# A change to a kernel

A Trainium2 kernel in raw Bass. Each change is traced through the code before it is run; then its result is given, and at the end why.

## The inputs

From the reference program:

~~~python
D_MODEL = 1024
BATCH = 1
SEQ = 256
DEPTH = 2
HEAD_DIM = 64
ROPE_THETA = 10000.0
A_Q_HEADS = 8
A_KV_HEADS = 2
A_WINDOW = 128
A_BLOCK = 128
B_Q_HEADS = 8
B_Q_RANK = 256
B_IDX_HEADS = 8
B_IDX_DIM = HEAD_DIM
B_TOPK_MAX = 256
B_QBLOCK = 128
C_HEADS = 16
C_BLOCK = 256
C_TOPK = 3
C_QCHUNK = 16
D_FF = 4 * D_MODEL
N_EVEN = (DEPTH + 1) // 2
N_ODD = DEPTH // 2
DN_ALPHA = (2 * DEPTH) ** 0.25
DN_BETA = (8 * DEPTH) ** -0.25
LN_EPS = 1e-5
RMS_EPS = 1e-6
AB_WIDTHS = (A_Q_HEADS * HEAD_DIM, A_KV_HEADS * HEAD_DIM, A_KV_HEADS * HEAD_DIM,
             B_Q_RANK, HEAD_DIM, HEAD_DIM, B_IDX_DIM, B_IDX_HEADS)
AB_IN_WIDTH = sum(AB_WIDTHS)
AB_MIX_WIDTH = (A_Q_HEADS + B_Q_HEADS) * HEAD_DIM
C_WIDTH = C_HEADS * HEAD_DIM
N_A_LAYERS = DEPTH // 2
N_B_LAYERS = DEPTH - N_A_LAYERS
HGRN_EXPAND = 128
HGRN_HEADS = D_MODEL // HGRN_EXPAND
HGRN_DK = HGRN_EXPAND
HGRN_DV = D_MODEL // HGRN_HEADS
HGRN_CHUNK = 64
MLA_HEADS = 16
MLA_NOPE = 128
MLA_ROPE = 64
MLA_V = 128
def setup_inputs(seed=0):
    out = dict(first_inputs(seed))
    for name, value in second_inputs(seed + 1).items():
        if name != "x":
            out[name + "_2"] = value
    return out
def setup_inputs(seed=0):
    import zlib
    import numpy as np
    out = dict(_drawn_inputs(seed))
    spreads = {}
    factors = {'ab_q_norm': 8.0,
     'ab_sinks': 6.295,
     'hgrn_norm_2': 3.351,
     'hgrn_g_norm_2': 4.693,
     'mla_norm_2': 8.0,
     'mla_q_norm_2': 8.0,
     'kv_in_norm_2': 8.0,
     'kv_norm_2': 8.0,
     'final_norm_2': 8.807,
     'mlp_norm_2': 4.258}
    for name, (base, spread) in spreads.items():
        noise = np.random.default_rng([zlib.crc32(name.encode()), seed]).standard_normal(out[name].shape)
        drawn = base * np.exp(spread * noise) if base else spread * noise
        out[name] = __import__('jax').numpy.asarray(drawn.astype(out[name].dtype))
    for name, factor in factors.items():
        out[name] = (out[name] * factor).astype(out[name].dtype)
    return out
~~~

## The kernel

This version passes the check below. Parts that the changes do not touch are left out, as marked.

~~~python
# ... lines 1 to 3 stand in the diff
D = 1024
SEQ = 256
P = 128
TT = SEQ // P
KT = D // P
HD = 64
D_FF = 4 * D
HEADS_A, KV_A, HEADS_B, HEADS_C = 8, 2, 8, 16
TOPK = min(256, SEQ // 4)
IDX_HEADS = 8
HG_HEADS = 8
MLA_HEADS, NOPE, ROPE = 16, 128, 64
RANK = 256
ALPHA = (2 * 2) ** 0.25
LN_EPS, RMS_EPS = 1e-5, 1e-6
# ... lines 19 to 37 left out
    _at += _n
NCOLS = _at
LEVELS = 8
N_CONST = 4 + LEVELS
TWO_PI = 6.283185307179586
PI_BELOW = 3.1415925
# ... lines 44 to 50 stand in the diff
        out.append(math.floor(x / step) * step)
        x -= out[-1]
    return out + [x]
TWO_PI_PARTS = _parts(TWO_PI, 8, 4)
HTF = 0
ADAW = HTF + 2048
ADAC = ADAW + 3 * D
GATE = ADAC + 3 * D
SCR = GATE + D
ARENA = SCR + 7424
START_BUFS = 4
# ... lines 62 to 64 left out
def two_block_kernel(nc, stream, ada_w, ada_b, x, x_t, pos, cols, ln_g, ln_b, sinks, g_norm, final_norm,
# ... lines 66 to 71 left out
    with ctx:
        def sb(name, shape, dt=f32):
            return ctx.enter_context(nc.sbuf_tensor(name, shape, dt))
        def sem(name):
            return ctx.enter_context(nc.semaphore(name))
# ... lines 77 to 79 left out
        X = sb("X", [P, TT, D])
        hT_hi = sb("hT_hi", [P, KT, SEQ], f32r)
        hT_lo = sb("hT_lo", [P, KT, SEQ], f32r)
        R = sb("R", [P, 2, KT, SEQ], f32r)
        A = sb("A", [P, ARENA])
# ... lines 85 to 91 left out
        cosT = sb("cosT", [P, SEQ])
        sinT = sb("sinT", [P, SEQ])
        vec = sb("vec", [P, NCOLS])
        silu_c = sb("silu_c", [P, KT])
        zero8 = sb("zero8", [P, KT])
        sc_c = sb("sc_c", [P, KT])
        bi_c = sb("bi_c", [P, KT])
        tmp_c = sb("tmp_c", [P, 4, KT])
        rc = sb("rc", [P, 2])
        sink_r = sb("sink_r", [P, HEADS_A])
        lb_c = sb("lb_c", [P, 2, KT])
# ... lines 103 to 109 stand in the diff
        B = [ctx.enter_context(nc.psum_tensor(f"bank{i}", [P, 512], f32)) for i in range(8)]
        def arena(at, *shape):
            n = 1
            for s in shape:
                n *= s
# ... lines 115 to 120 left out
        hTf = arena(HTF, KT, SEQ)
        cT_f = arena(HTF + 1024, 2, SEQ)
        ada_acc, gate_r = arena(ADAC, 3 * D), arena(GATE, D)
        ANGLES = SCR + 6 * D
        START_CONSTS = HTF + 3 * 512
        gate_bufs = [((0, 2), X[:, :, :].rearrange("p t d -> p (t d)")), ((2, 5), arena(ADAW, 3 * D)),
# ... lines 127 to 132 left out
        N = arena(SCR, TT, D)
# ... lines 134 to 138 left out
        AB_QK = SCR
# ... lines 140 to 142 left out
        AB_TMP = AB_IX + 768
        TURNED = HTF + 1536
        AB_SCORE = AB_TMP + 1024
        AB_MASK = AB_SCORE + 384
        C_V, C_QK = SCR, SCR + 2048
        C_TMP = C_QK + 4096
        H_Q, H_K, H_F, H_V, H_G, H_ST = 0, 2048, 4096, 6144, 8192, 10240
        H_S01 = H_ST + 2048
        H_TMP = H_S01 + 1024
        H_GN = H_TMP + 2048
        H_E = H_GN + P
        L_QN, L_KN, L_QR, L_KR, L_V = 2048, 6144, 10240, 12288, 12544
# ... lines 155 to 165 left out
        ld_start = [sem(f"ld_start{i}") for i in range(START_BUFS)]
        (hi_done, lo_done, unit_done, fill_done, fill_read, u_ready, v_step, y_done, y_read, rstd_ready,
         n_ready, pair_turned, pair_f, pair_ready, x_ready) = map(sem, (
            "hi_done", "lo_done", "unit_done", "fill_done", "fill_read", "u_ready", "v_step", "y_done", "y_read",
            "rstd_ready", "n_ready", "pair_turned", "pair_f", "pair_ready", "x_ready"))
        ld_adas = [sem(f"ld_ada{i}") for i in range(3)]
        (ld_const, ld_row, ld_gate, ld_level, ld_bias, ld_sink, ld_vec, ld_pos, ld_x, ld_xt, ld_gn, ld_rope2, ld_fn) = map(sem, (
            "ld_const", "ld_row", "ld_gate", "ld_level", "ld_bias", "ld_sink", "ld_vec", "ld_pos", "ld_x", "ld_xt", "ld_gn", "ld_rope2",
            "ld_fn"))
        (consts_ready, c_exp, ang_ready, trig_done, ada_used, gate_used, acc_zero, ada_col, col_ready, gate_ps, gate_read, turn_f,
         turn_ps, roped, s_done, max_done, exp_done, t_done, pt_done, pv_done, o_done) = map(sem, (
# ... lines 177 to 186 stand in the diff
            pp = A[:, HTF + 384 * (n % 2):][:, 0:384], A[:, HTF + 768 + 384 * (n % 2):][:, 0:384]
            if n < 8:
                kv = n // (HEADS_A // KV_A)
                return dict(qk=[(tile_at(AB_QK, n // 2), tile_at(AB_QK, 4 + kv), 64 * (n % 2), HD)],
                            v=[A[:, AB_TOK + 256 * t + 64 * kv:][:, 0:64] for t in range(TT)], dv=HD, mask="band",
                            scale=HD ** -0.5, sink=n, o=tile_at(AB_QK, n // 2), oc=64 * (n % 2), pp=pp,
                            units=(AB + 1, AB + 2, AB + 5 + n // 4))
            if n < 16:
                h = n - 8
                return dict(qk=[(tile_at(AB_QK, 8 + h // 2), tile_at(AB_QK, 6), 64 * (h % 2), HD)],
                            v=[A[:, AB_TOK + 256 * t + 128:][:, 0:64] for t in range(TT)], dv=HD, mask="chosen",
                            scale=HD ** -0.5, sink=None, o=tile_at(AB_QK, 8 + h // 2), oc=64 * (h % 2), pp=pp,
                            units=(AB + 1, AB + 3, AB + 4))
            if n < 32:
                h = n - 16
                q, k = 4 * (h // 4) + (h % 4) // 2, 4 * (h // 4) + 2 + (h % 4) // 2
                return dict(qk=[(tile_at(C_QK, q), tile_at(C_QK, k), 64 * (h % 2), HD)],
                            v=[A[:, C_V + D * t + 64 * h:][:, 0:64] for t in range(TT)], dv=HD, mask="causal",
                            scale=HD ** -0.5, sink=None, o=tile_at(C_QK, q), oc=64 * (h % 2), pp=pp,
                            units=(CU + h // 4, CU + 4 + 2 * (h // 4), CU + 5 + 2 * (h // 4)))
            h = n - 32
            return dict(qk=[(tile_at(L_QN, h), tile_at(L_KN, h), 0, NOPE),
                            (tile_at(L_QR, h // 2), tile_at(L_KR, 0), 64 * (h % 2), ROPE)],
                        v=[A[:, L_V + 2 * D * t + 128 * h:][:, 0:128] for t in range(TT)], dv=128, mask="causal",
                        scale=(NOPE + ROPE) ** -0.5, sink=None, o=tile_at(L_QN, h), oc=0, pp=pp,
                        units=(ML + 1, ML + 4) + ((ML + 3, ML + 5, ML + 6) if h < 8 else (ML + 7, ML + 8, ML + 9)))
        O_TILES = {"ab": [tile_at(AB_QK, j) for j in (0, 1, 2, 3, 8, 9, 10, 11)],
# ... lines 214 to 227 left out
        def downs(u0, groups, after=None):
# ... lines 229 to 233 left out
        def ab_steps():
# ... lines 235 to 241 left out
            rope = lambda tile: [("rope", AB_TMP, TURNED, AB_QK + 256 * tile, 512)]
# ... lines 243 to 262 left out
        def c_steps():
# ... lines 264 to 268 left out
            rope = lambda j: [("rope", C_TMP, TURNED, C_QK + 512 * j, 512)]
# ... lines 270 to 336 left out
        def bound(b, what, last_unit, sb_, second=None, lead=()):
# ... lines 338 to 344 left out
        STEPS += bound(3, "lnrms", M1 + 31, own("hgrn"), lead=(HG, HG + 1)) + hg_steps()
        STEPS += bound(4, "rms", HG + 19, own("mlp")) + [("mlp", 2, M2, None)]
        STEPS += bound(5, "rms", M2 + 31, own("kv_in"), own("mla"), lead=(ML,)) + mla_steps()
# ... lines 348 to 356 left out
        def _(sp):
            def load(u, s):
                sp.dma_start(raw[:, s, :], stream[u]).then_inc(raw_full[s], 16)
            def load_start(k):
                if k >= START_BUFS:
                    sp.wait_ge(ada_used, adas_before(0, k - START_BUFS + 1))
                sp.dma_start(START_BUF(A, k), ada_w[0, k, :, 0:2 * D]).then_inc(ld_start[k % START_BUFS], 16)
            sp.dma_start(vec[:, :], cols).then_inc(ld_vec, 16)
            sp.dma_start(rc[:, :], rope_cols).then_inc(ld_pos, 16)
            sp.dma_start(A[:, ANGLES:ANGLES + SEQ].bitcast(mybir.dt.int32), pos.partition_broadcast(P)).then_inc(ld_pos, 16)
# ... lines 367 to 378 stand in the diff
            load(3, 3)
            for (k0, k1), buf in gate_bufs[:-1]:
                sp.dma_start(buf.rearrange("p (k n) -> p k n", n=D),
                             ada_w[0, k0:k1, :, 2 * D:3 * D].rearrange("k p n -> p k n")).then_inc(ld_gate, 16)
            with sp.Fori(1, UNITS // SLOTS) as i:
                for s in range(SLOTS):
                    sp.wait_ge(lo_done, SLOTS * i + (s + 1 - SLOTS))
                    load(SLOTS * i + s, s)
            for u in range(UNITS // SLOTS * SLOTS, UNITS):
                sp.wait_ge(lo_done, u + 1 - SLOTS)
                load(u, u % SLOTS)
            for t in range(TT):
                sp.wait_ge(out_ready, t + 1)
                sp.dma_start(out[t * P:(t + 1) * P, :], N[:, t, :]).then_inc(stored, 16)
            sp.wait_ge(stored, 16 * TT)
        @block.gpsimd
        def _(pool):
            def split(u, s):
                pool.wait_ge(hi_done, u + 1)
                pool.tensor_tensor(w_lo[:, s, :], raw[:, s, :], w_hi[:, s, :], ALU.subtract).then_inc(lo_done, 1)
            with pool.Fori(0, UNITS // SLOTS) as i:
                for s in range(SLOTS):
                    split(SLOTS * i + s, s)
            for u in range(UNITS // SLOTS * SLOTS, UNITS):
# ... lines 403 to 409 stand in the diff
            led = set()
            def claim(b):
                if b in held:
                    pe.wait_ge(*held[b])
            def weights(u):
# ... lines 415 to 423 left out
            def fill(u, part, parts, form, src, reader):
# ... lines 425 to 429 left out
                if u not in led:
# ... lines 431 to 433 left out
                    if u:
                        pe.wait_ge(pair_ready, made[src])
# ... lines 436 to 462 left out
            def lead(units):
                for t in range(TT):
                    if t == 1:
                        groups(1)
                    for i, u in enumerate(units):
# ... lines 468 to 472 left out
                        for k in range(KT):
                            if i == 0 and k % 4 == 0:
                                pe.wait_ge(pair_ready, n["pair"] - 1 + k // 4)
# ... lines 476 to 491 left out
            def down_last(u, rows_, wait_second):
                w = [parts_of(u + i, 2) for i in range(2)]
                for i, t, h in [(0, 0, 0), (0, 0, 1), (1, 0, 0), (1, 0, 1), (0, 1, 0), (1, 1, 0), (0, 1, 1), (1, 1, 1)]:
                    if (i, t, h) == (1, 0, 0):
                        wait_second()
                    c = slice(512 * h, 512 * h + 512)
                    for k in range(2):
                        m = mm3(B[4 + 2 * t + h][:, :], rows_[i][0][:, k, P * t:P * t + P], rows_[i][1][:, k, P * t:P * t + P],
                                w[i][0][:, k, c], w[i][1][:, k, c], False, i == 1 and k == 1)
                    if t == 1 and h == 1:
                        m.then_inc(unit_done, 1)
                    elif i == 1:
                        m.then_inc(y_done, 1)
            def group(b, tiles, out=None):
                claim(b)
                for i, tile in enumerate(tiles):
                    m = pe.transpose(B[b][:, P * i:P * i + P], tile, ident[:, :])
                n["pair"] += 1
                m.then_inc(pair_turned, 1)
# ... lines 511 to 519 stand in the diff
                for u in h["units"]:
                    pe.wait_ge(*ready[(u, max(part for u_, part in ready if u_ == u))])
                if k >= 2:
                    pe.wait_ge(exp_done, k - 1)
                for t in range(TT):
                    o = bank[:, 0:128] if t == 0 else bank[:, 128:384]
                    for i, (q, kk, off, w) in enumerate(h["qk"]):
                        pe.matmul(o, q[off:off + w, P * t:P * t + P], kk[off:off + w, 0:P * (t + 1)], start=i == 0,
                                  stop=False, skip_group_check=True)
                    if h["mask"] == "chosen":
# ... lines 530 to 611 left out
            for step in STEPS:
# ... lines 613 to 673 left out
                elif kind == "turn":
                    name, j = a
                    tiles = O_TILES[name]
# ... lines 677 to 680 left out
                elif kind in ("down", "last"):
                    u, g = a[0], a[1]
                    if kind == "down" and a[2]:
                        if n["y"]:
                            pe.wait_ge(y_read, n["y"])
                        pe.wait_ge(gate_read, n["gates"])
                        if n["turned"] == "hg":
                            pe.wait_ge(ho_read, TT)
# ... lines 689 to 695 left out
                    if kind == "down":
                        weights(u)
                        pe.wait_ge(pair_ready, made[(names[g // 4], g % 4)])
                        down(u, u % SLOTS, *rows_of(g), a[2])
                    else:
                        weights(u + 1)
                        pe.wait_ge(pair_ready, made[(names[g[1] // 4], g[1] % 4)])
                        down_last(u, [rows_of(g_) for g_ in g], lambda: None)
                elif kind == "bound":
                    b, what, _, _, second, units = a
                    n["y"] += 2 * TT
# ... lines 707 to 712 stand in the diff
                        elif b < 3:
                            gate()
                        if not units:
                            groups(1)
                        made["h"] = n["pair"]
                elif kind == "mlp":
                    mlp(a[0], a[1])
                elif kind == "level":
                    l = a[0]
                    for g in range(2):
                        if l == 0:
                            pe.wait_ge(silu_done, 8)
                            if g == 0 and n["y"]:
                                pe.wait_ge(y_read, n["y"])
                        elif l < LEVELS:
                            pe.wait_ge(lv_used, 2 * (l - 1) + g + 1)
# ... lines 729 to 737 left out
                        m.then_inc(lv_ps, 1)
# ... lines 739 to 764 left out
        def _(act):
# ... lines 766 to 776 left out
            def turned(b, j, scale, bias):
                t = j // 2 % 2
                n["pair"] += 1
                act.wait_ge(pair_turned, n["pair"] - 4)
                for i in range(4):
                    k = 4 * (j % 2) + i
                    ins = act.activation(hTf[:, k, P * t:P * t + P], B[b][:, P * i:P * i + P], ACT.Identity,
                                         scale=scale[:, k:k + 1], bias=bias[:, k:k + 1])
                ins.then_inc(pair_f, 1)
            def normalise(t, rms):
# ... lines 787 to 793 stand in the diff
                src = ada_w[s, k + i] if isinstance(i, int) else ada_w[s, i + k]
                act.dma_start(ada_part(part), src[:, D * part:D * part + D]).then_inc(ld_adas[part], 16)
            def ada_begin(s):
                act.wait_ge(acc_zero, s + 2)
                act.dma_start(ada_acc[0:1, :], ada_b[s:s + 1, :]).then_inc(ld_bias, 16)
# ... lines 799 to 801 left out
            def mlp(m, u0, s_ada):
                f0 = n["fill"]
                def relu(k, kp, u):
# ... lines 805 to 807 left out
                    act.activation(u_f[:, kp, :], B[(f0 + kp) % 2][:, :], ACT.Relu).then_inc(fill_read, 1)
# ... lines 809 to 823 left out
                for k in (PAIRS - 2, PAIRS - 1):
                    relu(k, k % 2, T_unit(u0, k))
                    ahead(T_unit(u0, k))
                    if k < PAIRS - 1:
                        ahead(D_unit(u0, k - 1))
                        if s_ada:
                            for part in range(3):
                                load_ada(s_ada, KT - 1, part)
                n["fill"] += PAIRS
            act.dma_start(sink_r[:, :], sinks.partition_broadcast(P)).then_inc(ld_sink, 16)
            act.wait_ge(ld_vec, 16)
            act.activation(silu_c[:, :], vec[:, 0:KT], ACT.Exp, scale=-1.0).then_inc(c_exp, 1)
# ... lines 836 to 842 stand in the diff
            for step in STEPS:
                kind, a = step[0], step[1:]
                if kind == "finish" and a[0] == 0:
                    act.wait_ge(ld_xt, 16)
                    act.wait_ge(col_ready, 1)
                    for j in range(4):
                        for k in (2 * j, 2 * j + 1):
                            ins = act.activation(hTf[:, k, :], hTf[:, k, :], ACT.Identity, scale=sc_c[:, k:k + 1],
                                                 bias=bi_c[:, k:k + 1])
                        ins.then_inc(pair_f, 1)
                    n["pair"] = 4
                    act.wait_ge(pair_ready, 4)
                    (k0, _), buf = gate_bufs[-1]
                    act.dma_start(buf, ada_w[0, k0, :, 2 * D:3 * D]).then_inc(ld_gate, 16)
                elif kind == "angles":
                    act.wait_ge(ang_ready, 1)
                    for i, dst in enumerate((sinT, cosT)):
                        ins = act.activation(dst[:, :], arena(ANGLES + SEQ * (2 + i), SEQ), ACT.Sin)
                    ins.then_inc(trig_done, 1)
                elif kind in ("gate", "gate0"):
                    act.wait_ge(gate_ps, n["gates"] + 1)
                    act.wait_ge(y_read, 4 * n["gates"]) if n["gates"] else None
                    for h in range(2):
                        ins = act.activation(gate_r[:, 512 * h:512 * h + 512], B[4 + h][:, :], ACT.Identity,
                                             bias=ones[:, 0:1])
                    ins.then_inc(gate_read, 1)
# ... lines 869 to 909 left out
                elif kind == "turn2":
# ... lines 911 to 913 left out
                    for k in range(2):
                        ins = act.activation(cT_f[:, k, :], B[3][:, 256 * k:256 * k + 256], ACT.Identity,
                                             scale=vec[:, a[1] + k:a[1] + k + 1], bias=zero8[:, 0:1])
# ... lines 917 to 931 left out
                elif kind == "head":
                    k, first, last = a
                    if k < last:
# ... lines 935 to 941 left out
                        act.activation(pb[:, 0:128], bank[:, 0:128], ACT.Exp, bias=nb[:, k % 4, 0:1], scale=h["scale"],
                                       accum_out=sm[:, k % 4, 0:1])
                        if h["sink"] is not None:
                            act.activation(sk[:, k % 4, :], nb[:, k % 4, :], ACT.Exp,
                                           bias=sink_r[:, h["sink"]:h["sink"] + 1])
                        act.activation(pb[:, 128:384], bank[:, 128:384], ACT.Exp, bias=nb[:, k % 4, 1:2],
                                       scale=h["scale"], accum_out=sm[:, k % 4, 1:2]).then_inc(exp_done, 1)
                    if first <= k - 2 < last:
# ... lines 950 to 952 left out
                        act.activation(head(k - 2)["pp"][1], B[6][:, 0:384], ACT.Copy).then_inc(pt_done, 1)
                elif kind == "turn":
                    name, j = a
                    n["pair"] += 1
                    if j >= 2:
                        act.wait_ge(pair_ready, n["pair"] - 2)
                    elif j == 0:
                        act.wait_ge(pair_ready, n["pair"] - 1)
                        act.wait_ge(roped, n["rope"])
                    act.wait_ge(pair_turned, n["pair"] - 4)
                    at = STAGE[name][j % 2]
                    act.activation(A[:, at:at + 512], B[j][:, :], ACT.Copy).then_inc(pair_f, 1)
                elif kind == "rows":
                    act.wait_ge(pair_turned, n["pair"] - 4)
                    if n["x"]:
                        act.wait_ge(x_ready, TT * n["x"])
# ... lines 969 to 971 left out
                elif kind == "final_row":
                    act.wait_ge(pair_turned, n["pair"] - 4)
                    act.dma_start(rows[:, 0, :], final_norm.partition_broadcast(P)).then_inc(ld_fn, 16)
                elif kind == "down":
                    ahead(a[0])
                elif kind == "bound":
                    b, what, last_unit, scales, second, _ = a
# ... lines 979 to 1000 stand in the diff
                        n["x"] += 1
                    if debug is not None:
                        act.wait_ge(x_dbg, a[0] + 1)
                        act.dma_start(debug[a[0]].rearrange("(t p) d -> p t d", p=P), X[:, :, :]).then_inc(dumped, 16)
                        act.wait_ge(dumped, 16 * (a[0] + 1))
                elif kind == "mlp":
                    mlp(a[0], a[1], a[2])
                elif kind == "hg_start":
                    act.wait_ge(pair_ready, n["pair"])
# ... lines 1010 to 1013 left out
                    act.wait_ge(lb_in, 1)
                    act.activation(tmp_c[:, 2, :], tmp_c[:, 0, :], ACT.Exp)
                    act.activation(tmp_c[:, 3, :], tmp_c[:, 1, :], ACT.Exp).then_inc(lb_exp, 1)
                elif kind == "level" and a[0] == LEVELS:
                    for g in range(2):
                        act.wait_ge(lv_ps, 2 * LEVELS + g + 1)
                        act.activation(A[:, H_S01 + 512 * g:H_S01 + 512 * g + 512], B[6 + g][:, :],
                                       ACT.Copy).then_inc(s01_done, 1)
                elif kind == "hg_out":
                    t = a[0]
                    act.wait_ge(ho_ps, t + 1)
                    if t == 0:
                        act.wait_ge(lv_used, 2 * LEVELS)
                    else:
                        act.wait_ge(ho_read, t)
                    for i in range(2):
                        ins = act.activation(A[:, H_TMP + 512 * i:][:, 0:512], B[4 + 2 * t + i][:, :], ACT.Square)
                    ins.then_inc(ho_sq, 1)
                elif kind == "turn_tile":
                    t = a[0]
                    for j in range(2):
                        n["pair"] += 1
                        act.wait_ge(pair_turned, n["pair"] - 4)
                        act.activation(hTf[:, 4 * j:4 * j + 4, P * t:P * t + P],
# ... lines 1038 to 1044 stand in the diff
                v.wait_ge(v_step, n["step"])
            def mark(ins):
                n["step"] += 1
# ... lines 1048 to 1066 stand in the diff
                                                in1=mv[:, t, 1:2], op0=ALU.mult, op1=ALU.add))
                    link(v.tensor_scalar(ve[:, t:t + 1], ve[:, t:t + 1], RMS_EPS, None, ALU.add))
                else:
                    link(v.tensor_scalar(ve[:, t:t + 1], mv[:, t, 1:2], LN_EPS, None, ALU.add))
            def row_root(t, rms):
                link(v.bn_aggr(mv[:, t, :], bn[:, t, :, :]))
                variance(t, rms)
                ins = inverse_root(t, 1)
                if not rms:
                    link(ins)
# ... lines 1077 to 1082 stand in the diff
                link(v.tensor_copy(hi, f))
                v.tensor_tensor(lo, f, hi, ALU.subtract).then_inc(pair_ready, 1)
            def split_tile(t, hi, lo):
                for j in range(2):
                    c = slice(4 * j, 4 * j + 4)
                    split(hTf[:, c, P * t:P * t + P], hi[:, c, P * t:P * t + P], lo[:, c, P * t:P * t + P])
            def ada(s, k, part):
                c = slice(D * part, D * part + D)
                if s == 0 and part == 0:
                    v.wait_ge(ld_start[k % START_BUFS], 16 * (k // START_BUFS + 1))
# ... lines 1093 to 1099 stand in the diff
                v.scalar_tensor_tensor(out=ada_acc[:, c], in0=w, scalar=silu_c[:, k:k + 1], in1=ada_acc[:, c],
                                       op0=ALU.mult, op1=ALU.add).then_inc(ada_used, 1)
            def mlp(m, u0, s_ada):
                p0, st = n["plain"], n["step"]
                def square(k, kp, step, u_free):
                    v.wait_ge(fill_read, k + (p0 + 1))
                    v.tensor_tensor(u_f[:, kp, :], u_f[:, kp, :], u_f[:, kp, :], ALU.mult).then_inc(v_step, 1)
                    v.wait_ge(v_step, step + 1)
                    if u_free is not None:
                        v.wait_ge(unit_done, u_free + 1)
                    v.tensor_copy(u_hi[kp], two(u_f[:, kp, :])).then_inc(v_step, 1)
                    v.wait_ge(v_step, step + 2)
                    v.tensor_tensor(u_lo[kp], two(u_f[:, kp, :]), u_hi[kp], ALU.subtract).then_inc(u_ready, 1)
                square(0, 0, st, None)
# ... lines 1114 to 1120 stand in the diff
                        if s_ada and j == 0:
                            for part in range(3):
                                c = slice(D * part, D * part + D)
                                v.wait_ge(ld_adas[part], 16 * i + 16 * (KT * (s_ada - 1) + 1))
                                v.wait_ge(ada_used, 3 * i + adas_before(s_ada))
                                v.scalar_tensor_tensor(out=ada_acc[:, c], in0=ada_part(part),
                                                       scalar=silu_c[:, bass.ds(i, 1)], in1=ada_acc[:, c],
                                                       op0=ALU.mult, op1=ALU.add).then_inc(ada_used, 1)
                st += 4 + 4 * LOOPS
                for k in (PAIRS - 2, PAIRS - 1):
                    square(k, k % 2, st, D_unit(u0, k - 2))
# ... lines 1132 to 1147 left out
            for i, dst in ((0, ident), (1, perm), (0, ident_b), (2, causal_b), (3, band_b)):
                ins = v.tensor_copy(dst[:, :], cst[:, i, :])
# ... lines 1150 to 1172 left out
            def finish(s):
# ... lines 1174 to 1178 left out
                else:
# ... lines 1180 to 1184 left out
                    v.tensor_tensor(bi_c[:, :], tmp_c[:, 1, :], shift, ALU.add).then_inc(col_ready, 1)
            for step in STEPS:
                kind, a = step[0], step[1:]
                if kind == "finish":
                    if a[0] == 0:
                        finish(0)
                        for j in range(4):
                            c = slice(2 * j, 2 * j + 2)
                            split(hTf[:, c, :], hT_hi[:, c, :], hT_lo[:, c, :])
# ... lines 1194 to 1200 stand in the diff
                        v.wait_ge(gate_used, k + 1)
                elif kind in ("gate", "gate0"):
                    n["gates"] += 1
                    v.wait_ge(gate_ps, n["gates"])
                    if n["gates"] in (1, 3):
                        zero_acc()
                elif kind == "fill":
                    u, part, parts, form, src, reader, dst = a
                    n["plain"] += reader == "plain"
                    if reader == "plain":
                        n["u"][u] = n["plain"]
                    if reader in ("silu", "forget", "gate"):
# ... lines 1213 to 1215 left out
                        v.wait_ge(e_done, n["e"])
                        link(v.tensor_scalar(e, e, 1.0, None, ALU.add))
                        link(v.reciprocal(e, e))
                        if reader == "silu":
                            v.tensor_tensor(dst, dst, e, ALU.mult).then_inc(silu_done, 1)
                        elif reader == "gate":
# ... lines 1222 to 1226 left out
                            v.tensor_tensor(g4, g4, gb, ALU.mult).then_inc(silu_done, 1)
# ... lines 1228 to 1272 left out
                elif kind == "index":
# ... lines 1274 to 1279 left out
                    for t in range(TT):
                        c = slice(128 * t, 128 + 256 * t)
                        r = A[:, AB_IX + 384 * (h % 2):][:, 0:384][:, c]
                        if h == 0:
                            ins = v.tensor_scalar(score[:, c], r, iw[:, t, h:h + 1], None, ALU.mult)
                        else:
                            ins = v.scalar_tensor_tensor(out=score[:, c], in0=r, scalar=iw[:, t, h:h + 1],
# ... lines 1287 to 1301 left out
                elif kind == "chosen":
                    link(v.tensor_scalar(chosen_b[:, :], score, TAKEN / 2, NEG, ALU.is_gt, ALU.mult))
                    for t in range(TT):
                        c = slice(256 * t, 256 * t + P)
                        ins = v.tensor_tensor(chosen_b[:, c], chosen_b[:, c], causal_b[:, :], ALU.min)
# ... lines 1307 to 1317 left out
                            link(v.tensor_scalar(mx[:, k % 4, :], mx[:, k % 4, :], h["scale"], None, ALU.mult))
# ... lines 1319 to 1322 left out
                            v.tensor_scalar(nb[:, k % 4, :], mx[:, k % 4, :], -h["scale"], None,
                                            ALU.mult).then_inc(max_done, 1)
# ... lines 1325 to 1339 left out
                elif kind == "bound":
                    b, what, last_unit, _, second, _ = a
                    if b == 0:
                        v.wait_ge(ld_x, 16)
                    def residual(t):
                        for h in range(2):
# ... lines 1346 to 1349 left out
                            y, c = B[4 + 2 * t + h], slice(512 * h, 512 * h + 512)
                            if b < 4:
                                ins = v.tensor_tensor(N[:, t, c], y[:, :], gate_r[:, c], ALU.mult)
                            else:
                                ins = v.tensor_tensor(X[:, t, c], y[:, :], X[:, t, c], ALU.add)
                            ins.then_inc(y_read, 1)
                            n["y"] += 1
                            v.wait_ge(y_read, n["y"])
# ... lines 1358 to 1364 stand in the diff
                            v.wait_ge(ld_row, 32 * n["row"])
                        link(v.tensor_tensor(X[:, t, :], N[:, t, :], rows[:, 0, :], ALU.mult))
                        v.tensor_tensor(X[:, t, :], X[:, t, :], rows[:, 1, :], ALU.add).then_inc(x_ready, 1)
                        n["x"] += 1
                        v.wait_ge(x_ready, n["x"])
# ... lines 1370 to 1379 stand in the diff
                        normalised()
# ... lines 1381 to 1407 stand in the diff
                    elif what != "final":
                        n["n"] += TT
                    if debug is not None:
                        v.sem_inc(x_dbg, 1)
                elif kind == "mlp":
                    mlp(a[0], a[1], a[2])
                elif kind == "hg_start":
# ... lines 1415 to 1419 left out
                    v.tensor_tensor(tmp_c[:, 1, :], l1, tmp_c[:, 2, :], ALU.subtract).then_inc(lb_in, 1)
                    v.wait_ge(lb_exp, 1)
# ... lines 1422 to 1425 left out
                elif kind == "level":
# ... lines 1427 to 1432 left out
                    for g in range(2):
                        v.wait_ge(lv_ps, 2 * l + g + 1)
# ... lines 1435 to 1458 left out
                elif kind == "hg_out":
# ... lines 1460 to 1462 left out
                    sq = A[:, H_TMP:H_TMP + 1024].rearrange("p (h v) -> p h v", h=HG_HEADS)
# ... lines 1464 to 1469 left out
                    for i in range(2):
                        rb = rstd[:, 8 * t + 4 * i:8 * t + 4 * i + 4].unsqueeze(2).to_broadcast([P, 4, P])
                        ins = v.tensor_tensor(o[:, 4 * i:4 * i + 4, :], ps[i], rb, ALU.mult)
# ... lines 1473 to 1561 left out
~~~

## The check

Each version is built for the chip and then run in the instruction-level simulator with its race detector on. The run must end, and the outputs must be finite and agree with the reference within bounds. A version can fail by a data race, a semaphore race, a deadlock, NaN or inf, wrong values, a read of memory that it has not written, or a refusal by the build. The simulator fills memory that was never written with NaN and refuses most reads of bytes that still belong to an earlier tile.

## Change 1, to the kernel above

~~~diff
--- before.py
+++ after.py
@@ -1,3 +1,4 @@
+import math
 import concourse.bass as bass
 from concourse import mybir
 from contextlib import ExitStack
@@ -44,7 +45,6 @@
 GUESS = 1597463007.0
 ROUNDER = 1.5 * 2.0 ** 23
 def _parts(x, bits, n):
-    import math
     out = []
     for _ in range(n - 1):
         step = 2.0 ** (math.floor(math.log2(abs(x))) - bits + 1)
@@ -103,7 +103,8 @@
         bn = sb("bn", [P, TT, 2, 6])
         mv = sb("mv", [P, TT, 2])
         ve = sb("ve", [P, 16])
-        nw = sb("nw", [P, 2, 16])
+        nw = sb("nw", [P, 1, 16])
+        ss = sb("ss", [P, TT, 2])
         nmr = sb("nmr", [P, TT])
         rstd = sb("rstd", [P, 16])
         mx, nb, sm, sk, ri = (sb(x_, [P, 4, 2]) for x_ in ("mx", "nb", "sm", "sk", "ri"))
@@ -177,10 +178,10 @@
             "consts_ready", "c_exp", "ang_ready", "trig_done", "ada_used", "gate_used", "acc_zero", "ada_col", "col_ready", "gate_ps",
             "gate_read", "turn_f", "turn_ps", "roped", "s_done", "max_done", "exp_done", "t_done", "pt_done", "pv_done",
             "o_done"))
-        (ix_ps, ix_relu, ix_used, chosen, e_done, silu_done, lb_in, lb_exp, lv_ps, lv_used, s01_done, ho_ps, ho_sq, ho_read, sq_done, o_ready,
+        (ix_ps, ix_relu, ix_used, chosen, e_done, silu_done, lb_in, lb_exp, lv_ps, lv_used, s01_done, ho_ps, ho_sq, ho_read, sq_done, half_ready, o_ready,
          out_ready, stored, dumped, x_dbg) = map(sem, (
             "ix_ps", "ix_relu", "ix_used", "chosen", "e_done", "silu_done", "lb_in", "lb_exp", "lv_ps", "lv_used", "s01_done",
-            "ho_ps", "ho_sq", "ho_read", "sq_done", "o_ready", "out_ready", "stored", "dumped", "x_dbg"))
+            "ho_ps", "ho_sq", "ho_read", "sq_done", "half_ready", "o_ready", "out_ready", "stored", "dumped", "x_dbg"))
         C_T = {"cq_ab": (R_lo[:, 4:6, :], R_lo[:, 6:8, :]), "cq": (hT_hi[:, 4:6, :], hT_lo[:, 4:6, :]),
                "ckv": (hT_hi[:, 6:8, :], hT_lo[:, 6:8, :])}
         def head(n):
@@ -367,12 +368,12 @@
             sp.dma_start(A[:, START_CONSTS:START_CONSTS + 4 * P], consts[:, 0:4 * P]).then_inc(ld_const, 16)
             for k in range(START_BUFS):
                 load_start(k)
+            for k in range(START_BUFS, KT):
+                if k == KT - 1:
+                    load(0, 0)
+                load_start(k)
             sp.wait_ge(consts_ready, 1)
             sp.dma_start(hTf, x_t.rearrange("(k p) t -> p k t", p=P)).then_inc(ld_xt, 16)
-            for k in range(START_BUFS, KT):
-                load_start(k)
-                if k == 5:
-                    load(0, 0)
             load(1, 1)
             load(2, 2)
             sp.wait_ge(ada_used, adas_before(0, KT))
@@ -403,7 +404,7 @@
                 split(u, u % SLOTS)
         @block.tensor
         def _(pe):
-            n = dict(fill=0, rope=0, turn=0, plain=0, e=0, pair=0, c=0, gates=0, y=0, norm=0, q=0)
+            n = dict(fill=0, rope=0, turn=0, plain=0, e=0, pair=0, c=0, gates=0, y=0, norm=0, half=0)
             held = {}
             ready = {}
             made = {}
@@ -511,9 +512,12 @@
                 held[b] = (pair_f, n["pair"])
             def groups(t, banks=None):
                 n["norm"] += banks is None
-                if banks is None:
-                    pe.wait_ge(n_ready, n["norm"])
                 for j in range(2):
+                    if banks is None and t == 1 and j == 0:
+                        n["half"] += 1
+                        pe.wait_ge(half_ready, n["half"])
+                    elif banks is None:
+                        pe.wait_ge(n_ready, n["norm"])
                     group((banks or (2 * t, 2 * t + 1))[j], [N[:, t, P * f:P * f + P] for f in range(4 * j, 4 * j + 4)])
             def qk(k):
                 h, bank = head(k), B[4 + k % 2]
@@ -707,6 +711,7 @@
                     if what != "final":
                         if what == "lnrms":
                             n["norm"] += TT
+                            n["half"] += 1
                         groups(0)
                         if units:
                             lead(units)
@@ -787,7 +792,8 @@
                 n["rstd"] += 1
                 act.wait_ge(rstd_ready, n["rstd"])
                 bias = zero8[:, 0:1] if rms else nmr[:, t:t + 1]
-                act.activation(N[:, t, :], X[:, t, :], ACT.Identity, scale=rstd[:, t:t + 1], bias=bias).then_inc(n_ready, 1)
+                c = slice(512 * t, D)
+                act.activation(N[:, t, c], X[:, t, c], ACT.Identity, scale=rstd[:, t:t + 1], bias=bias).then_inc(n_ready, 1)
             def load_ada(s, k, part, i=0):
                 act.wait_ge(ada_used, adas_before(s, k - 1, part + 1) if isinstance(i, int) else
                             3 * i + adas_before(s, k - 1, part + 1))
@@ -836,7 +842,7 @@
             act.wait_ge(acc_zero, 1)
             act.dma_start(ada_acc[0:1, 0:2 * D], ada_b[0:1, 0:2 * D]).then_inc(ld_bias, 16)
             act.wait_ge(acc_zero, 2)
-            act.dma_start(gate_r[0:1, :], ada_b[0:1, 2 * D:3 * D]).then_inc(ld_bias, 16)
+            act.dma_start(gate_r[0:1, :], ada_b[0:1, 2 * D:3 * D]).then_inc(ld_gate, 16)
             act.wait_ge(ld_sink, 16)
             for u in range(SLOTS):
                 hi(u, u, 1)
@@ -979,22 +985,33 @@
                     rms = b >= 4
                     act.wait_ge(pair_ready, n["pair"])
                     def square(t):
-                        act.wait_ge(x_ready, TT * n["x"] + t + 1)
-                        act.activation(N[:, t, :], X[:, t, :], ACT.Square, accum_out=ve[:, 2 + t:3 + t]).then_inc(sq_done, 1)
+                        if what == "lnrms":
+                            act.wait_ge(x_ready, TT * n["x"] + t + 1)
+                        for h in range(2):
+                            if what != "lnrms":
+                                act.wait_ge(y_read, 4 * b + 2 * t + h + 1)
+                            c = slice(512 * h, 512 * h + 512)
+                            ins = act.activation(N[:, t, c], X[:, t, c], ACT.Square, accum_out=ss[:, t, h:h + 1])
+                        ins.then_inc(sq_done, 1)
                     if what == "lnrms":
                         normalise(0, False)
                         square(0)
                         normalise(1, False)
                         rms = True
                     for t in range(TT):
+                        if b >= 4:
+                            square(t)
                         normalise(t, rms)
                         if what == "lnrms" and t == 0:
                             square(1)
                         if what != "final":
                             if t == 0 and b < 3:
                                 act.wait_ge(col_ready, b + 2)
-                            for j in range(2):
-                                turned(2 * t + j, 2 * t + j, *scales)
+                            if t:
+                                n["pair"] += 1
+                            else:
+                                turned(0, 0, *scales)
+                            turned(2 * t + 1, 2 * t + 1, *scales)
                             ahead(last_unit - 1 + t)
                     SECOND = second
                     if a[0] < 4:
@@ -1038,7 +1055,7 @@
                                        B[2 * t + j][:, :].rearrange("p (k s) -> p k s", k=4), ACT.Copy).then_inc(pair_f, 1)
         @block.vector
         def _(v):
-            n = dict(step=0, plain=0, rope=0, pair=0, e=0, row=0, n=0, gates=0, x=0, y=0, u={})
+            n = dict(step=0, plain=0, rope=0, pair=0, e=0, row=0, n=0, gates=0, x=0, y=0, sq=0, root=0, half=0, u={})
             def link(ins):
                 n["step"] += 1
                 ins.then_inc(v_step, 1)
@@ -1048,19 +1065,24 @@
                 ins.then_inc(v_step, 1)
             def inverse_root(c0, w):
                 c = slice(c0, c0 + w)
-                y, t_, v_ = nw[:, 0, c], nw[:, 1, c], ve[:, c]
+                t_, v_ = nw[:, 0, c], ve[:, c]
                 i32 = mybir.dt.int32
-                link(v.tensor_scalar(y.bitcast(i32), v_.bitcast(i32), -0.5, GUESS, ALU.mult, ALU.add))
-                k = 1.0
+                ks = [1.0]
                 for _ in range(3):
+                    ks.insert(0, -abs(ks[0] / 2) ** (1 / 3) if ks[0] > 0 else abs(ks[0] / 2) ** (1 / 3))
+                y = rstd[:, c]
+                guess = GUESS + math.log2(abs(ks[0])) * 2.0 ** 23 - 2.0 ** 31 * (ks[0] < 0)
+                link(v.tensor_scalar(y.bitcast(i32), v_.bitcast(i32), -0.5, guess, ALU.mult, ALU.add))
+                for i, k in enumerate(ks[:3]):
                     if w == 1:
                         link(v.scalar_tensor_tensor(out=t_, in0=y, scalar=v_, in1=y, op0=ALU.mult, op1=ALU.mult))
                     else:
                         link(v.tensor_tensor(t_, y, v_, ALU.mult))
                         link(v.tensor_tensor(t_, t_, y, ALU.mult))
-                    link(v.scalar_tensor_tensor(out=y, in0=t_, scalar=-3.0 * k * k, in1=y, op0=ALU.add, op1=ALU.mult))
-                    k *= -2.0 * k * k
-                return v.tensor_scalar(rstd[:, c], y, 1.0 / k, None, ALU.mult)
+                    ins = v.scalar_tensor_tensor(out=y, in0=t_, scalar=-3.0 * k * k, in1=y, op0=ALU.add, op1=ALU.mult)
+                    if i < 2:
+                        link(ins)
+                return ins
             def variance(t, rms):
                 if rms:
                     link(v.scalar_tensor_tensor(out=ve[:, t:t + 1], in0=mv[:, t, 0:1], scalar=mv[:, t, 0:1],
@@ -1077,6 +1099,7 @@
                     ins = v.scalar_tensor_tensor(out=nmr[:, t:t + 1], in0=mv[:, t, 0:1], scalar=-1.0,
                                                  in1=rstd[:, t:t + 1], op0=ALU.mult, op1=ALU.mult)
                 ins.then_inc(rstd_ready, 1)
+                n["root"] += 1
             def split(f, hi, lo):
                 n["pair"] += 1
                 v.wait_ge(pair_f, n["pair"])
@@ -1093,7 +1116,7 @@
                 if s:
                     v.wait_ge(ld_adas[part], 16 * (KT * (s - 1) + k + 1))
                 if k == 0:
-                    v.wait_ge(ld_bias, 16 * (s + 2))
+                    v.wait_ge(ld_bias, 16 * (s + 1))
                 else:
                     v.wait_ge(ada_used, adas_before(s, k - 1, part + 1))
                 w = ada_part(part) if s else START_BUF(A, k)[:, c]
@@ -1114,7 +1137,7 @@
                 square(1, 1, st + 2, None)
                 if s_ada:
                     zero_acc()
-                    v.wait_ge(ld_bias, 16 * (s_ada + 2))
+                    v.wait_ge(ld_bias, 16 * (s_ada + 1))
                 with v.Fori(0, LOOPS) as i:
                     for j in range(2):
                         square(2 * i + (2 + j), j, 4 * i + (st + 4 + 2 * j), 4 * i + D_unit(u0, j))
@@ -1194,7 +1217,7 @@
                 elif kind == "angles":
                     angles()
                 elif kind == "gate_sum":
-                    v.wait_ge(ld_gate, 16 * len(gate_bufs))
+                    v.wait_ge(ld_gate, 16 * (len(gate_bufs) + 1))
                     for k in range(KT):
                         v.scalar_tensor_tensor(out=gate_r, in0=gate_w[k], scalar=silu_c[:, k:k + 1], in1=gate_r,
                                                op0=ALU.mult, op1=ALU.add).then_inc(gate_used, 1)
@@ -1358,7 +1381,28 @@
                             if b < 4:
                                 link(v.scalar_tensor_tensor(out=X[:, t, c], in0=X[:, t, c], scalar=ALPHA, in1=N[:, t, c],
                                                             op0=ALU.mult, op1=ALU.add))
-                            (link if h else mark)(v.bn_stats(bn[:, t, h, :], X[:, t, c]))
+                            if b < 4:
+                                (link if h else mark)(v.bn_stats(bn[:, t, h, :], X[:, t, c]))
+                    def half(rms):
+                        v.wait_ge(rstd_ready, n["root"])
+                        ins = (v.tensor_scalar(N[:, 1, 0:512], X[:, 1, 0:512], rstd[:, 1:2], None, ALU.mult) if rms else
+                               v.tensor_scalar(N[:, 1, 0:512], X[:, 1, 0:512], mv[:, 1, 0:1], rstd[:, 1:2],
+                                               ALU.subtract, ALU.mult))
+                        n["half"] += 1
+                        ins.then_inc(half_ready, 1)
+                    def stage():
+                        n["pair"] += 1
+                        v.wait_ge(pair_turned, n["pair"] - 4)
+                        for k in range(4):
+                            ins = v.tensor_scalar(hTf[:, k, P:2 * P], B[2][:, P * k:P * k + P], a[3][0][:, k:k + 1],
+                                                  a[3][1][:, k:k + 1], ALU.mult, ALU.add)
+                        ins.then_inc(pair_f, 1)
+                        v.wait_ge(pair_f, n["pair"])
+                        c, q = slice(0, 4), slice(P, 2 * P)
+                        link(v.tensor_copy(hT_hi[:, c, q], hTf[:, c, q]))
+                        v.tensor_tensor(hT_lo[:, c, q], hTf[:, c, q], hT_hi[:, c, q], ALU.subtract).then_inc(pair_ready, 1)
+                        c = slice(4, 8)
+                        split(hTf[:, c, q], hT_hi[:, c, q], hT_lo[:, c, q])
                     def affine(t):
                         if t == 0:
                             n["row"] += 1
@@ -1370,10 +1414,13 @@
                     def normalised():
                         n["n"] += 1
                         v.wait_ge(n_ready, n["n"])
-                    def second_root(t):
-                        v.wait_ge(sq_done, t + 1)
-                        link(v.tensor_scalar(ve[:, t:t + 1], ve[:, 2 + t:3 + t], 1.0 / D, RMS_EPS, ALU.mult, ALU.add))
+                    def square_root(t):
+                        n["sq"] += 1
+                        v.wait_ge(sq_done, n["sq"])
+                        link(v.tensor_tensor(ve[:, t:t + 1], ss[:, t, 0:1], ss[:, t, 1:2], ALU.add))
+                        link(v.tensor_scalar(ve[:, t:t + 1], ve[:, t:t + 1], 1.0 / D, RMS_EPS, ALU.mult, ALU.add))
                         inverse_root(t, 1).then_inc(rstd_ready, 1)
+                        n["root"] += 1
                     if what == "lnrms":
                         residual(0)
                         row_root(0, False)
@@ -1381,27 +1428,37 @@
                         affine(0)
                         residual(1)
                         row_root(1, False)
-                        second_root(0)
+                        half(False)
+                        square_root(0)
+                        v.wait_ge(half_ready, n["half"])
                         normalised()
                         affine(1)
                         split_tile(0, hT_hi, hT_lo)
-                        second_root(1)
-                        split_tile(1, hT_hi, hT_lo)
+                        square_root(1)
+                        half(True)
+                        stage()
                     for t in range(TT if what != "lnrms" else 0):
                         residual(t)
-                        row_root(t, b >= 4)
+                        if b < 4:
+                            row_root(t, False)
+                        else:
+                            square_root(t)
+                        if t == 1:
+                            half(b >= 4)
                         if t == 0 and b < 3:
                             finish(b + 1)
                         if t == 1 and what in ("ln", "rms"):
                             split_tile(0, hT_hi, hT_lo)
                     if what == "final":
+                        v.wait_ge(half_ready, n["half"])
                         v.wait_ge(ld_fn, 16)
                         for t in range(TT):
                             normalised()
                             v.tensor_tensor(N[:, t, :], N[:, t, :], rows[:, 0, :], ALU.mult).then_inc(out_ready, 1)
                     elif what != "lnrms":
-                        split_tile(1, hT_hi, hT_lo)
+                        stage()
                     if what == "ln":
+                        v.wait_ge(half_ready, n["half"])
                         for t in range(TT):
                             normalised()
                             affine(t)
~~~

### Trace

1. Hunks in order.
 - `import math` moves to module level.
 - `nw` becomes [P,1,16] and `ss` [P,TT,2] is new.
 - Semaphore `half_ready` is new.
 - The SP queue loads all of `load_start(4..7)` and `load(0, 0)` before `hTf`.
 - PE `groups` waits on `half_ready` for t=1, j=0; for lnrms PE adds 1 to `n["half"]`.
 - ACT `normalise` writes only columns 512:D of N for t=1.
 - The `gate_r` bias DMA moves from `ld_bias` to `ld_gate`.
 - ACT `square` works in halves into `ss`, and also runs for b >= 4; ACT drops the turn of pair 3 (bank 2).
 - `inverse_root` iterates in `rstd`, with pre-scaled constants `ks`.
 - Vector gains `half`, `stage` and `square_root`; `ada`, the mlp and `gate_sum` get new wait counts.

2. SP order and DMA counts. For k >= 4, `load_start` waits on `ada_used`, which Vector raises after `ld_start` and `ld_bias`; neither depends on `hTf` in the printed lines. `ld_bias` now gets one 16 from ACT for s=0 and one per later `ada_begin`, so 16*(s+1) is its full total at stage s. `ld_gate` gets one 16 per gate buffer and one for `gate_r`, so 16*(len+1) is also the full total. The lines that define `START_BUF` are left out. The counts close.

3. Inverse root. Is the scaling right? The step `(t_ - 3k²)*y` takes y = k·r to -2k³·r'. Backwards from 1: k2 = -0.794, k1 = 0.735, k0 = -0.716. `-abs(..)**(1/3)` negates after the power, so it is a real number. The guess adds log2(0.716)·2^23 and subtracts 2^31, which sets the sign bit of an int32 in range. A guess error near 9% falls to about 1e-2, 2e-4 and 1e-7 in three steps. The last step has scale 1 and returns unlinked for the caller's increment. Values hold.

4. Writing intermediates into `rstd`: can ACT still be reading it? In lnrms, `square_root(0)` first waits on `sq_done`, raised by ACT after `normalise(0, False)`. Before `square_root(1)`, Vector waits on `n_ready` for the second normalise and on `half_ready` for its own read of `rstd[:, 1:2]`. Both readers have finished.

5. N's halves. `normalise(1)` uses `slice(512, D)`; `half` writes 0:512. ACT's `square(1)` writes all of N[:,1,:] as a side output, but `square_root(1)` waits on `sq_done` before `half(True)`. In lnrms, `square(1)` waits on `x_ready`, which follows `affine(1)`, the reader of the first normalised N. No overlap remains open.

6. `y_read` for b >= 4: Vector makes four increments per bound, so bound b runs from 4b+1 to 4b+4. ACT waits on `4 * b + 2 * t + h + 1`, matching (t,h). X's half is written by the very instruction that increments. Both `ss` halves are written by ACT before its last one raises `sq_done`, and the engine is strict FIFO. `square_root` counts `n["sq"]` in the same order: two for each bound that squares. This closes.

7. `half_ready` counts. An lnrms bound gives two increments; PE adds one before `groups`, then one at t=1, and so waits on the second. Other bounds give one, and PE waits on that one. Final has no PE use. `rstd_ready` and `n["root"]` advance together in `row_root` and `square_root`. Counts agree.

8. `stage` operands: `tensor_scalar` reads one PSUM bank and two [P,1] fp32 columns of `sc_c`/`bi_c`, and writes SBUF, which is legal for Vector. `a[3]` is `scales`. For b < 3 the columns come from Vector's `finish`; ACT waits on `col_ready` before `turned(0, ...)`, and Vector has waited on that turn's `pair_f` in `split_tile(0)`. Ordered.

9. `pair_f` in one bound. Before the change ACT made all four increments of a bound in FIFO order. Let the count be F at entry. PE turns pairs 1 to 4 into banks 0, 1, 2, 3. ACT runs `turned(0, 0)` and `turned(1, 1)`, giving F+1 and F+2. At t=1 ACT does `n["pair"] += 1` with no instruction, then `turned(3, 3)`. Vector's `stage` raises `pair_f` for pair 3 with `ins.then_inc(pair_f, 1)` and then executes `v.wait_ge(pair_f, n["pair"])` with F+3.

10. Is ACT's increment for pair 4 held behind Vector's for pair 3? `turned` waits only on `act.wait_ge(pair_turned, n["pair"] - 4)`. PE raises that after the transposes into bank 3. PE's `groups(1)` at j=1 needs `n_ready` from ACT's own `normalise(1)`, and `claim(3)`, whose `held` entry is from an earlier use of bank 3. Neither path includes Vector's increment for pair 3. The printed body of `turned` has no wait on `pair_f`, and the ACT loop adds none between the skipped pair and `turned(3, 3)`.

11. Follow the bad order. Vector issues four `tensor_scalar` from bank 2. ACT finishes pair 4 and makes `pair_f` F+3. Vector's wait for F+3 passes though its own `tensor_scalar` has not completed, and `tensor_copy(hT_hi..., hTf...)` reads hTf[:, 0:4, P:2P] too early. The Trainium skill's VectorE page says the DRAIN does not make a same-engine read-after-write safe without a semaphore. So this wait is needed, and two unordered increments from different engines can meet it.

12. PE's later claim of bank 2 waits on the same count: `held[b] = (pair_f, n["pair"])` is F+3 there. A later wait on F+4 needs both increments and is sound. Other bounds with `stage` repeat the pattern: ln, rms and lnrms all call it.

13. Weighing. The arithmetic, counts for `half_ready`, `rstd_ready` and `y_read`, and N's halves close. What stays open is `pair_f`: two producers with no order and a wait on the middle value. It is met at the first bound, b=0. The missing order exists on every schedule, even where the timing happens to deliver Vector's increment first, and a detector of semaphore races should report it before a wrong value reaches an output. The dependent data race on hTf is a consequence of the same ambiguous wait. The forecast is a semaphore race on `pair_f`.

Verdict before the run: it fails with a semaphore race (chance of passing: 10 in 100).

### Result

The version failed with a semaphore race.

~~~text
SemaphoreRace: DVE (I-8873) waits for semaphore $120 pair_f >= 12, which can be met by Activation (I-6838) (incremented it to 12) and also by DVE (I-8871) (incremented it to 13): on hardware the wait may pass after either.
~~~

## Trying a fix

Steps 9 to 11 found this fault. DVE I-8873 is the wait in `stage`, `pair_f >= 12`, or F+3 with F at 9; Activation I-6838 is `turned(3, 3)`, DVE I-8871 the last `tensor_scalar`. The repair must put Activation's increment after DVE's.

~~~diff
--- before.py
+++ after.py
@@ -1010,4 +1010,5 @@
                             if t:
                                 n["pair"] += 1
+                                act.wait_ge(pair_f, n["pair"])
                             else:
                                 turned(0, 0, *scales)
~~~

ACT reaches F+4 only after Vector's F+3, so the waits in `stage` and for bank 2 have one meaning in every bound. No cycle shows: Vector's increment needs only pair 3's transposes, `half` and earlier ACT work, all ahead of the new wait. The risks are a left-out step where ACT's `n["pair"]` departs from the `pair_f` count, and a second fault hidden by the first. Both look less likely than a pass. Chance of passing: 82 in 100.

The patched version passed the check.

The run confirms that ACT's wait orders its last `pair_f` increment of a bound after Vector's; it was not run on a chip. The patch cures the fault. It gives up the overlap of `turned(3, 3)` with Vector's bank 2 work. "Vector's increment needs only pair 3's transposes, `half` and earlier ACT work" is too narrow: `split_tile(0, hT_hi, hT_lo)` and, with lead units, PE's t=0 part of `lead` also come first. Reading I-8871 as the last `tensor_scalar` is likely, not shown. "The repair must put Activation's increment after DVE's" is too strict: a semaphore of its own for the moved work would also cure the fault, with the counts redone.

## Why change 1 failed

The rule, from the message: a wait that either of two engines' increments can meet without the other proves neither. Before the change ACT alone raised `pair_f` in a bound, in program order, so each count named one turn.

A chip could be harmed too when ACT's increment comes first: the next `tensor_copy` reads the `hTf` columns just written, and the VectorE page of the Trainium skill measures stale reads where an op reads the tail of what the op directly before it wrote, with no semaphore between. Whether this copy, which starts at older columns, would read stale data is not shown.

The trace in hindsight. The forecast of the failure was right, and steps 9 to 11 decided it. Step 3 is false in "guess error near 9%": GUESS / (1.5·2^23) is about 126.955, which leaves an offset of 0.0676 in log2 against a log-linear spread of at most 0.129, so the guess is within about 5%. Its conclusion stands. Step 13's "met at the first bound, b=0" rests on left-out lines: the message names no bound, and the printed lines do not derive the entry count of 9. Step 8 names `sc_c`/`bi_c` for every bound, but bounds 3 to 6 pass `own(...)`, whose definition is left out; the fault does not depend on it. Step 12's wait, PE claiming bank 2 on that same count, was not reported; in the patched version `held` waits on a count that includes Vector's increment. That version's pass also settles the doubts in steps 2 to 8, for the simulator.

To carry over. When work that raised a shared counting semaphore moves to another engine, check every wait on an intermediate count. Among increments of 1 that the waiting engine does not already know to have landed, one that the wait does not count must be ordered after the increments that it counts, or after the wait itself. Where neither holds, add one of these orders, or give the moved work its own semaphore and recount both.
